# A change to a kernel

A Trainium2 kernel in raw Bass. Each change is traced through the code before it is run; then its result is given, and at the end why.

## The inputs

From the reference program:

~~~python
D_MODEL = 1024
BATCH = 1
SEQ = 512
DEPTH = 2
DEC_BATCH = 8
DEC_SEQ = 8
PAST_LEN = 512
PAGE_SIZE = 128
HEAD_DIM = 64
ML_HEADS = 4
RW_HEADS = 4
NSA_HEADS = 8
NSA_KV_HEADS = 2
NSA_GROUP = NSA_HEADS // NSA_KV_HEADS
ML_WIDTH = ML_HEADS * HEAD_DIM
RW_WIDTH = RW_HEADS * HEAD_DIM
NSA_WIDTH = NSA_HEADS * HEAD_DIM
KV_WIDTH = NSA_KV_HEADS * HEAD_DIM
MIX_WIDTH = ML_WIDTH + RW_WIDTH + NSA_WIDTH
ML_CHUNK = 64
ML_CONV = 4
ML_NORM_EPS = 1e-6
RW_LORA_W = 64
RW_LORA_A = 64
RW_LORA_G = 128
RW_GN_EPS = 64e-5
CMP_LEN = 32
CMP_STRIDE = 16
CMP_HID = 128
SEL_BLOCK = 64
SEL_TOPN = 8
WINDOW = 512
Q_BLOCK = 64
ROPE_THETA = 10000.0
D_FF = 2816
N_EXPERTS = 8
TOP_K = 2
D_EXP = 1408
RMS_EPS = 1e-6
NEG = -1e30
SEL_NEG = -1e9
FORCE_BONUS = 1e3
ML_COLS = 4 * ML_WIDTH + 2 * ML_HEADS
RW_COLS = 3 * RW_WIDTH + RW_LORA_W + RW_LORA_A + RW_LORA_G
NSA_COLS = NSA_WIDTH + 6 * KV_WIDTH + 3 * NSA_HEADS
N_IN = ML_COLS + RW_COLS + NSA_COLS
~~~

The reference program's inputs, by name, type and shape:

~~~text
x_prompt: float32 [1, 512, 1024]
x_sample: float32 [8, 8, 1024]
cache_nsa_kv: float32 [2, 40, 128, 4, 2, 64]
cache_win_kv: float32 [2, 8, 512, 2, 2, 64]
state_mlstm_C: float32 [2, 8, 4, 64, 64]
state_mlstm_n: float32 [2, 8, 4, 64]
state_mlstm_m: float32 [2, 8, 4]
state_mlstm_conv: float32 [2, 8, 3, 512]
state_rwkv_S: float32 [2, 8, 4, 64, 64]
state_rwkv_shift: float32 [2, 8, 1024]
page_table: int32 [8, 4]
norm_mix_w: float32 [2, 1024]
w_in: float32 [2, 1024, 3360]
ml_conv_w: float32 [2, 4, 512]
ml_conv_b: float32 [2, 512]
ml_b_i: float32 [2, 4]
ml_b_f: float32 [2, 4]
ml_norm_w: float32 [2, 256]
rw_mu: float32 [2, 1024]
rw_w0: float32 [2, 256]
rw_w2: float32 [2, 64, 256]
rw_a0: float32 [2, 256]
rw_a2: float32 [2, 64, 256]
rw_g2: float32 [2, 128, 256]
rw_k_k: float32 [2, 256]
rw_k_a: float32 [2, 256]
rw_r_k: float32 [2, 4, 64]
rw_ln_w: float32 [2, 256]
rw_ln_b: float32 [2, 256]
nsa_cmp_pos: float32 [2, 2, 32, 64]
nsa_cmp_w1: float32 [2, 2, 2048, 128]
nsa_cmp_w2: float32 [2, 2, 128, 64]
w_out: float32 [2, 1024, 1024]
norm_ffn_w: float32 [2, 1024]
ffn_w1: float32 [1, 1024, 2816]
ffn_w3: float32 [1, 1024, 2816]
ffn_w2: float32 [1, 2816, 1024]
moe_router: float32 [1, 1024, 8]
moe_w1: float32 [1, 8, 1024, 1408]
moe_w3: float32 [1, 8, 1024, 1408]
moe_w2: float32 [1, 8, 1408, 1024]
norm_final_w: float32 [1024]
~~~

## The kernel

This version passes the check below. Parts that the changes do not touch are left out, as marked.

~~~python
from contextlib import ExitStack
import numpy as np
import concourse.bass as bass
from concourse import mybir
F32 = mybir.dt.float32
F32R = mybir.dt.float32r
I32 = mybir.dt.int32
ALU = mybir.AluOpType
ACT = mybir.ActivationFunctionType
AX = mybir.AxisListType
P = 128
D = 1024
KD = D // P
SEQ = 512
NB = 8
TS = 8
NS_TOK = NB * TS
T = SEQ + NS_TOK
HALF = T // 2
PT = SEQ // P
TILES = [(i * P, P) for i in range(PT)] + [(SEQ, NS_TOK)]
DEPTH = 2
PAST = 512
PAGES = PAST // P
HD = 64
# ... lines 26 to 29 left out
FC = 11
NEG = -1e30
SCALE = HD ** -0.5
CQ, CK, CV, CO = 0, 2, 4, 6
CR, CWA, CRK, CRV, CG = 8, 10, 11, 13, 15
CNQ, CCK, CCV, CSK, CSV, CWK, CWV, CGATE = 16, 20, 21, 22, 23, 24, 25, 26
NCH = 27
# ... lines 37 to 121 left out
class Chain:
    def __init__(self, eng, sem):
        self.eng, self.sem, self.n = eng, sem, 0
    def __call__(self, ins, *signals):
# ... lines 126 to 128 left out
        for s in signals:
            self.eng.sem_inc(s, 1)
# ... lines 131 to 145 left out
def build(nc, A):
    with ExitStack() as ctx:
        sems = {}
        FIRST = ("mix_norm", "proj_", "w_in_", "conv_", "shift_", "f_", "exp_args", "m_rows", "rows_", "m_out", "ml_",
# ... lines 150 to 152 left out
        def S(name):
            if name not in sems:
                part = name.startswith(FIRST)
                if part or name.startswith(SECOND):
                    if used[part] == len(shared):
                        shared.append(ctx.enter_context(nc.semaphore(f"part_{len(shared)}")))
                    sems[name] = shared[used[part]]
                    used[part] += 1
                else:
                    sems[name] = ctx.enter_context(nc.semaphore(name))
            return sems[name]
# ... lines 164 to 176 left out
        cols_buf = put_at("cols_buf", NCH * T, place["cols"])
        small = put_at("small", 1400, place["small"])
        h_buf = put_at("h_buf", 5 * 2 * 256, place["h"])
        arena = put_at("arena", ARENA, place["arena"])
        page_buf = put_at("page_buf", NB * PAGES, place["page"], I32, 1)
        UNIT = FC * P
# ... lines 183 to 189 left out
        ps_buf = ctx.enter_context(nc.psum_tensor("ps_buf", [P, 8, 512], F32))
# ... lines 191 to 193 left out
        ident = tb("ident")
# ... lines 195 to 200 left out
        cols = cols_buf[:, :].rearrange("p (k t) -> p k t", t=T)
        HB = h_buf[:, :].rearrange("p (m i c) -> p m i c", m=2, i=5)
# ... lines 203 to 234 left out
        def bank(i, n=512, rows=P):
            return ps_buf[0:rows, i, 0:n]
        sync = nc.sync
# ... lines 238 to 244 stand in the diff
        rwpad = sp1.take(8, 1 + SEQ + NB * 9)
        def pad_p(pad, c, h, j, n=SEQ):
# ... lines 247 to 252 left out
        GT = sp2.take(5, P)
        qs = sp2.take(2, T)
        qmask = sp2.take(NB, NS_TOK)
        v1 = sp2.take(5, 260)
        wk = sp2.take(5, 256)
        DT = sp2.take(512)
        STb = sp2.take(512)
        Cp = sp2.take(260)
# ... lines 261 to 278 left out
        TK = tk_flat.rearrange("p (i c) -> p i c", i=5)
        XU = sp3.take(2, 256)
        S0 = sp3.take(256)
        mid = sp3.take(2, 4)
        RW_AT = (0, CR * T)
        M1 = [cols_buf[:, c:c + 1024].rearrange("p (h c) -> p h c", h=4) for c in RW_AT]
        M2 = [cols_buf[:, c + 1024:c + 2048].rearrange("p (h c) -> p h c", h=4) for c in RW_AT]
        Dm = [cols_buf[:, c + 2048:c + 2560] for c in RW_AT]
        Dt = [cols_buf[:, c + 2560:c + 3072] for c in RW_AT]
        S0s = sp3.take(2, NB, P)
        rmask = sp3.take(NB, 64)
# ... lines 290 to 294 left out
        def kr(j, i, which, n, lo=0, hi=P):
            o = 2 * TILES[i][0] + which * n
            return KR[lo:hi, j, o:o + n]
# ... lines 298 to 324 left out
        qrot = Space(cols_buf, 0, 4 * T).take(4, T)
        sp6 = Space(arena, 9 * UNIT, XL_AT)
# ... lines 327 to 333 left out
        htmp = Space(cols_buf, 2 * FC * T, NCH * T).take(2, T)
        def raw(slot, nk):
            return arena[:, slot * UNIT:slot * UNIT + nk * P]
# ... lines 337 to 346 stand in the diff
        def halves(v):
            return v.rearrange("p (a t) -> p a t", a=2)
# ... lines 349 to 353 left out
        def unit_products(slot, nk, size, xh, xl, b, before=None):
            wh = part(slot, 0, nk, size).rearrange("p (k c) -> p k c", c=P)
            wl = part(slot, 1, nk, size).rearrange("p (k c) -> p k c", c=P)
            for k in range(nk):
                if before:
                    before(k)
                for n_, (w, m) in enumerate(((wh, xh), (wh, xl), (wl, xh))):
                    f_, l_ = k == 0 and n_ == 0, k == nk - 1 and n_ == 2
# ... lines 362 to 364 left out
        def meet(eng, who):
            eng.drain().then_inc(S("phase_ended"), 1)
            meets[who] += 1
            eng.wait_ge(S("phase_ended"), 3 * meets[who])
        def norm_act(a, tag, rs, final=False):
            ac = nc.scalar
            for k in range(KD):
# ... lines 372 to 377 stand in the diff
                for k in range(KD):
                    ac.wait_ge(S(tag + "_scaled"), k + 1)
                    a(ac.copy(XH[:, k, :], ntmp[:, k % 3, :]), S(tag + "_hi"))
        def norm_pe(tag):
            for k in range(KD):
                nc.tensor.wait_ge(S(tag + "_squares"), k + 1)
                last = wide(6, tb("ones"), squares[:, k, :], k == 0, k == KD - 1)
# ... lines 385 to 400 left out
        def proj_sp(l):
            for c in range(NCH):
                if c >= 3:
                    sync.wait_ge(S("proj_split"), c - 2)
                sync.dma_start(raw(c % 3, KD), A["w_in"][l * NCH + c].rearrange("p k c -> p (k c)"))\
                    .then_inc(S(f"w_in_{c % 3}"), 16)
        def proj_hi(a, c):
# ... lines 408 to 418 stand in the diff
                if c >= 3:
                    nc.tensor.wait_ge(S("proj_out"), c - 2)
                b = 2 + 2 * (c % 3)
                unit_products(c % 2, KD, KD * P, XH, XL, b,
# ... lines 423 to 430 stand in the diff
                    proj_hi(a, c + 2)
# ... lines 432 to 434 left out
                if c < 4 or 8 <= c < 16:
                    pad, k, h = (qkpad, c, 3) if c < 4 else (rwpad, c - 8, 1)
                    a(nc.scalar.copy(pad[:, k, h:h + HALF], bank(b, HALF)))
                    a(nc.scalar.copy(pad[:, k, h + HALF:h + SEQ], bank(b + 1, rest)))
                    a(nc.scalar.copy(pad_s(pad, k, h, h), s64), S("proj_out"))
# ... lines 440 to 443 left out
                else:
                    a(nc.scalar.copy(halves(cols[:, c, :]), two(b)), S("proj_out"))
# ... lines 446 to 488 left out
        def rows_dve(v):
# ... lines 490 to 521 left out
            v(ve.tensor_tensor(til(RT), G[0:4, 0:SEQ].rearrange("p (c t) -> p c t", t=P),
                               seg12[0:4, 0, 0:4].unsqueeze(2).to_broadcast([4, 4, P]), ALU.add))
            v(ve.tensor_tensor(seg(RT), G[0:4, SEQ:T].rearrange("p (b t) -> p b t", t=TS),
                               seg12[0:4, 0, 4:12].unsqueeze(2).to_broadcast([4, NB, TS]), ALU.add), S("exp_args"))
            v(ve.tensor_copy(seg12[0:4, 2, 0:4], R[0:4, RM, P - 1:SEQ:P]))
            v(ve.tensor_copy(seg12[0:4, 2, 4:12], R[0:4, RM, SEQ + TS - 1:T:TS]), S("m_out"))
        def rows_act(a):
            ac = nc.scalar
            ac.wait_ge(S("rows_start"), 1)
            a(ac.activation(G[96:120, :], cols[64:88, CGATE, :], ACT.Sigmoid))
            ac.wait_ge(S("f_abs"), 1)
# ... lines 533 to 562 stand in the diff
                    last = pe.matmul(o, ident[0:n, 0:n], mask, start=False, stop=True)
                last.then_inc(S("ml_logd"), 1)
                for h in range(4):
                    j, f = h // 2, h % 2
                    last = pe.matmul(ps_buf[0:n, 1 + f, j * n:j * n + n], cols[64 * f:64 * f + 64, CK + j, t0:t0 + n],
                                     cols[64 * f:64 * f + 64, CQ + j, t0:t0 + n], start=True, stop=True)
# ... lines 569 to 572 left out
                else:
                    pe.wait_ge(S("ml_state"), i + 1)
                for j in range(2):
                    o = ps_buf[0:n, 3, j * 130:j * 130 + 130]
                    if i < 4:
                        pe.matmul(o, qs[:, j, t0:t0 + n], Cp[:, j * 130:j * 130 + 130], start=True, stop=False)
# ... lines 579 to 585 left out
                    for f in range(2):
                        last = pe.matmul(ps_buf[0:n, 3, j * 130 + 65 * f:j * 130 + 65 * f + 65],
                                         STb[0:n, (2 * f + j) * n:(2 * f + j) * n + n],
                                         v1[0:n, i, (2 * j + f) * 65:(2 * j + f) * 65 + 65], start=False, stop=f == 1)
                last.then_inc(S("ml_num"), 1)
                if i < 4:
                    for j in range(2):
                        last = pe.matmul(ps_buf[:, 4, j * 130:j * 130 + 130], wk[:, i, 128 * j:128 * j + 128],
                                         v1[:, i, 130 * j:130 * j + 130], start=True, stop=True)
                    last.then_inc(S("ml_add"), 1)
                else:
                    for j in range(2):
                        pe.wait_ge(S("ml_vm"), j + 1)
                        for g in range(3):
                            nb = min(3, NB - 3 * g)
                            last = pe.matmul(ps_buf[:, 4 + g, 0:nb * 130], wk[0:64, 4, 128 * j:128 * j + 128],
                                             vm[0:64, 3 * g:3 * g + nb, :], start=True, stop=True)
                        last.then_inc(S("ml_add"), 1)
        def ml_act(a):
# ... lines 605 to 611 stand in the diff
                                    bias=GT[0:n, i, h:h + 1]))
                ac.sem_inc(S("ml_D"), 1)
                if i < 4:
# ... lines 615 to 623 stand in the diff
            v(ve.tensor_copy(gates[:, 0:4, :], GT[:, 0:4, 96:120]))
            ve.wait_ge(S("ml_spread"), 1)
# ... lines 626 to 639 stand in the diff
                ve.wait_ge(S("ml_kq"), i + 1)
                ve.wait_ge(S("ml_D"), i + 1)
# ... lines 642 to 644 left out
                if i == 4:
                    ve.wait_ge(S("ml_qmask_used"), 1)
                    v(ve.tensor_tensor(qmask, qs[:, 1, SEQ:T].unsqueeze(1).to_broadcast([P, NB, NS_TOK]),
# ... lines 648 to 652 left out
                v(ve.tensor_tensor(den[0:n, 0:4], den[0:n, 0:4], GT[0:n, i, 64:68], ALU.max))
                v(ve.reciprocal(den[0:n, 4:8], den[0:n, 0:4]))
                v(ve.tensor_tensor(HB[0:n, 0, i, :].rearrange("p (h d) -> p h d", h=4), num[:, :, 0:HD],
                                   den[0:n, 4:8].unsqueeze(2).to_broadcast([n, 4, HD]), ALU.mult))
# ... lines 657 to 663 left out
                else:
# ... lines 665 to 673 left out
                    ve.sem_inc(S("ml_final"), 1)
        def rwprep_pe():
# ... lines 676 to 698 left out
            for i, (t0, n) in enumerate(TILES):
                if i >= 2:
                    pe.wait_ge(S("rw_rows_out"), i - 1)
# ... lines 702 to 707 left out
        def rwprep_act(a):
# ... lines 709 to 714 left out
            ac.sem_inc(S("rw_kk_len"), 1)
# ... lines 716 to 727 left out
            ac.sem_inc(S("rw_g_out"), 1)
# ... lines 729 to 736 left out
        def rwprep_dve(v):
# ... lines 738 to 766 left out
            ve.sem_inc(S("rw_cum"), 1)
# ... lines 768 to 792 left out
            for i, (t0, n) in enumerate(TILES):
                ve.wait_ge(S("rw_rows"), i + 1)
                b = 6 - 2 * (i % 2)
                v(ve.tensor_copy(TK[0:n, i, 0:512], ps_buf[0:n, b, 0:512]))
                v(ve.tensor_copy(TK[0:n, i, 512:768], ps_buf[0:n, b + 1, 0:256]), S("rw_rows_out"))
# ... lines 798 to 800 left out
        def rw_pe():
            pe = nc.tensor
            rounds = [0, 0]
# ... lines 804 to 811 stand in the diff
                            lo, hi = 64 * f, 64 * f + 64
                            last = pe.matmul(ps_buf[0:n, 4 * s_ + b + f, j * 2 * n:(j + 1) * 2 * n], m[lo:hi, j, t0:t0 + n],
                                             KR[lo:hi, j, 2 * t0:2 * t0 + 2 * n], start=True, stop=True)
                        last.then_inc(S(sig), 1)
                for s_, i in enumerate(group):
                    n = TILES[i][1]
                    pe.wait_ge(S("rw_D1"), i + 1)
                    for q in range(4):
                        last = pe.transpose(ps_buf[0:n, 4 * s_, q * n:q * n + n], Dt[s_][0:n, q * n:q * n + n], ident[0:n, 0:n])
                    last.then_inc(S("rw_D1T"), 1)
                n, L = TILES[group[0]][1], levels(group[0])
                for k in range(1, L):
                    for s_ in range(len(group)):
                        rounds[s_] += 1
                        pe.wait_ge(S(f"rw_level_{s_}"), rounds[s_])
                        for q in range(4):
                            last = pe.matmul(ps_buf[0:n, 4 * s_, q * n:q * n + n], M1[s_][0:n, q, 0:n],
# ... lines 829 to 841 left out
        def rw_tile_pe(i, s_):
            pe = nc.tensor
            t0, n = TILES[i]
            pe.wait_ge(S("rw_inv"), i + 1)
            if i < 4:
                pe.wait_ge(S("rw_state"), i + 1)
            else:
                pe.wait_ge(S("rw_state_in"), 16)
            for j in range(2):
                o = ps_buf[0:n, 3, P * j:P * j + P]
                if i < 4:
                    pe.matmul(o, kr(j, i, 0, n), S0[:, P * j:P * j + P], start=True, stop=False)
                else:
                    pe.wait_ge(S("rw_kmask"), j + 1)
                    for b in range(NB):
                        last = pe.matmul(o, kmask[:, b, :], S0s[:, j, b, :], start=b == 0, stop=False)
                    last.then_inc(S("rw_kmask_used"), 1)
                for f in range(2):
                    c = P * j + 64 * f
# ... lines 861 to 866 stand in the diff
                last = pe.matmul(ps_buf[0:n, 3, 256 + 64 * h:256 + 64 * h + 64], Dt[s_][0:n, q * n:q * n + n],
                                 XU[0:n, 0, 64 * h:64 * h + 64], start=True, stop=True)
            last.then_inc(S("rw_U"), 1)
# ... lines 870 to 894 stand in the diff
                    pe.wait_ge(S("rw_umask"), j + 1)
                    for g in range(2):
                        o = ps_buf[:, 2 * j + g, 0:512]
                        pe.matmul(o, TK[0:n, i, P * j:P * j + P], umask[0:n, 4 * g:4 * g + 4, :], start=True, stop=False)
# ... lines 899 to 904 stand in the diff
            rounds = [0, 0]
            for group in RW_GROUPS:
                n, L = TILES[group[0]][1], levels(group[0])
                mask = tb("rwp" if n == P else "rws", n)[:, 0:2 * n].unsqueeze(1).to_broadcast([n, 2, 2 * n])
                def lev(k):
                    return tb("lev", n)[:, P * k:P * k + n].unsqueeze(1).to_broadcast([n, 4, n])
# ... lines 911 to 916 left out
                for s_, i in enumerate(group):
                    ve.wait_ge(S("rw_prods"), i + 1)
                    masked(M1, s_, 0)
                    v(ve.tensor_tensor(q4(Dt[s_]), M1[s_][0:n, :, 0:n], lev(0), ALU.mult))
# ... lines 921 to 948 left out
                ve.sem_inc(S("rw_inv"), 1)
                if pair:
                    grow(2, Dt, 1, S("rw_inv"))
                for i in group:
                    rw_tile_dve(v, i)
        def rw_tile_dve(v, i):
            ve = nc.vector
            t0, n = TILES[i]
            def spread(dst, j, which, sig):
                v(ve.tensor_tensor(dst, kr(j, 4, which, 64).unsqueeze(1).to_broadcast([P, NB, 64]),
                                   tb("segbt").rearrange("p (b t) -> p b t", b=NB), ALU.mult), S(sig))
            if i == 4:
                spread(kmask, 0, 0, "rw_kmask")
                spread(rmask, 0, 1, "rw_rmask")
                ve.wait_ge(S("rw_kmask_used"), 1)
# ... lines 964 to 982 stand in the diff
                        ve.wait_ge(S("rw_add"), 1)
                    for m, src in ((umask, XU[0:64, 1, P * j:P * j + P]), (vmask, TK[0:64, 4, 512 + P * j:512 + P * j + P])):
                        v(ve.tensor_tensor(m[0:64], src.unsqueeze(1).to_broadcast([64, NB, P]),
                                           tb("segsb", 64).unsqueeze(2).to_broadcast([64, NB, P]), ALU.mult))
                    ve.sem_inc(S("rw_umask"), 1)
                ve.wait_ge(S("rw_add"), 2)
                for j in range(2):
                    for g in range(2):
                        w = S0s[:, j, 4 * g:4 * g + 4, :]
                        v(ve.tensor_tensor(w, w, ps_buf[:, 2 * j + g, 0:512].rearrange("p (b c) -> p b c", b=4), ALU.add))
                    v(ve.tensor_tensor(S0s[:, j], S0s[:, j], prod[:, j, 4:12].unsqueeze(2).to_broadcast([P, NB, P]), ALU.mult))
                ve.sem_inc(S("rw_final"), 1)
        def head_norm_var(v, m):
            ve = nc.vector
            hb = h_buf[:, 1280 * m:1280 * m + 1280].rearrange("p (g d) -> p g d", d=HD)
# ... lines 998 to 1000 left out
            v(ve.tensor_tensor(hb, hb, mean.unsqueeze(2).to_broadcast([P, 20, HD]), ALU.subtract))
# ... lines 1002 to 1004 left out
        def head_norm_scale(v, m):
            ve = nc.vector
            hb = h_buf[:, 1280 * m:1280 * m + 1280].rearrange("p (g d) -> p g d", d=HD)
            var = n64b[:, 20 * m:20 * m + 20]
            ve.wait_ge(S("hn_root"), m + 1)
            v(ve.reciprocal(var, var))
# ... lines 1011 to 1016 stand in the diff
                for j in range(2):
# ... lines 1018 to 1030 left out
            a(nc.scalar.activation(var, var, ACT.Sqrt), S("hn_root"))
        def hn_pe():
            pe = nc.tensor
            for m in range(2):
                pe.wait_ge(S("hn_done"), m + 1)
                for j in range(2):
                    for i, (t0, n) in enumerate(TILES):
                        b = 2 * (2 * (1 - m) + j)
                        o = ps_buf[:, b, t0:t0 + n] if i < 4 else ps_buf[:, b + 1, 0:n]
                        last = pe.transpose(o, HB[0:n, m, i, P * j:P * j + P], ident[0:n, 0:n])
                    last.then_inc(S("hn_T"), 1)
        ROPED = [(CNQ, 0), (CNQ + 1, 1), (CNQ + 2, 2), (CNQ + 3, 3), (CSK, None), (CWK, None)]
        def cmp_pe():
            pe = nc.tensor
            for r_, (c, _) in enumerate(ROPED):
# ... lines 1046 to 1050 left out
            for w, c in enumerate((CSV, CWV)):
                for i, (t0, n) in enumerate(TILES):
                    o = ps_buf[0:n, 2 * w, i * P:i * P + P] if i < 4 else ps_buf[0:n, 2 * w + 1, 0:P]
                    last = pe.transpose(o, cols[:, c, t0:t0 + n], ident)
# ... lines 1055 to 1083 left out
        def cmp_act(a):
# ... lines 1085 to 1093 left out
            ac.sem_inc(S("at_vrows_out"), 1)
# ... lines 1095 to 1102 left out
        def cmp_dve(v):
# ... lines 1104 to 1117 left out
            for j in range(2):
# ... lines 1119 to 1122 left out
                ve.sem_inc(S("cmp_in"), 1)
# ... lines 1124 to 1151 left out
        def at_pe():
            pe = nc.tensor
            def scores(u):
                i, br, g, h = UNITS[u]
                t0, n, b = P * i, width(u), u % 3
# ... lines 1157 to 1230 left out
        def at_dve(v):
            ve = nc.vector
            for s_ in range(NU + 5):
# ... lines 1234 to 1257 left out
                if ends_branch(s_ - 4):
# ... lines 1259 to 1264 left out
                    for g in range(2):
                        dst = oacc[:, i, :, 64 * g:64 * g + 64]
                        src = ps_buf[:, 5 + br, 256 * g:256 * g + 256].rearrange("p (h d) -> p h d", h=4)
# ... lines 1268 to 1273 left out
                    ve.sem_inc(S("at_acc"), 1)
# ... lines 1275 to 1280 left out
        def sa_pe():
# ... lines 1282 to 1299 left out
            def turn(u):
# ... lines 1301 to 1305 left out
                pe.transpose(ps_buf[0:64, 5, 0:P], Sb[:, u % 3, SEQ:T], ident).then_inc(S("sa_T"), 1)
# ... lines 1307 to 1377 left out
        def sa_dve(v):
# ... lines 1379 to 1423 left out
            for g in range(2):
                v(ve.tensor_tensor(osamp[:, :, 64 * g:64 * g + 64],
                                   ps_buf[:, 7, 128 * g:128 * g + 128].rearrange("p (q d) -> p q d", q=2),
                                   sgate[:, :, g, 0].unsqueeze(2).to_broadcast([P, 2, HD]), ALU.mult))
# ... lines 1428 to 1440 left out
            for q in range(2):
# ... lines 1442 to 1453 stand in the diff
                    nc.scalar.wait_ge(S("wo_x"), k - 1)
                a(nc.scalar.copy(split_v[:, k % 2, :], hmix[:, k, :]), S("wo_x_hi"))
                if k < 3:
                    wo_hi(a, k)
# ... lines 1458 to 1471 stand in the diff
                if c >= 3:
                    nc.tensor.wait_ge(S("wo_out"), c - 2)
                b = 2 * (c % 3)
                unit_products(c % 3, KD, UNIT, XH, XL, b,
# ... lines 1476 to 1544 left out
        def nk_of(u):
            return KD if u < 2 * FC else FC
        def ex_sp(e):
            for u in range(NUN):
                sync.wait_ge(S("g_raw_free"), e * NUN + (u + 1))
                src = A["w13"][e * 2 * FC + u] if u < 2 * FC else A["w2"][e * KD + (u - 2 * FC)]
                sync.dma_start(raw(u % 3, nk_of(u)), src).then_inc(S(f"g_raw_in_{u % 3}"), 16)
        def ex_act(a, e):
            ac = nc.scalar
# ... lines 1554 to 1560 stand in the diff
                    ac.wait_ge(S("g_h"), e * FC + (f + 1))
                    a(ac.activation(halves(sg[:, f % 2, :]), two(0), ACT.Silu), S("g_silu"))
# ... lines 1563 to 1569 stand in the diff
                pe.wait_ge(S("g_w_ready"), e * NUN + (u + 1))
                if u < 2 * FC:
# ... lines 1572 to 1576 left out
                    unit_products(u % 3, KD, UNIT, XH, XL, 2 * w)\
# ... lines 1578 to 1608 left out
        def iteration_ends(eng, tag):
            eng.drain().then_inc(S(tag + "_arrived"), 1)
            eng.wait_ge(S(tag + "_go"), 1)
            eng.sem_inc(S(tag + "_left"), 1)
        def clear(tag):
# ... lines 1614 to 1627 left out
            sync.sem_inc(S(tag + "_go"), 1)
# ... lines 1629 to 1642 left out
        with nc.Block() as block:
            @block.vector
            def _(eng):
# ... lines 1646 to 1649 left out
                eng.sem_inc(S("g_out_free"), FREE_OUT)
                eng.sem_inc(S("g_h"), 2)
                with eng.Fori(0, DEPTH) as l:
# ... lines 1653 to 1674 left out
                    meet(eng, "dve")
# ... lines 1676 to 1681 left out
            def _(eng):
                a = Chain(eng, S("act_chain"))
                eng.wait_ge(S("g_in"), 80)
                with eng.Fori(0, DEPTH) as l:
                    eng.wait_ge(S("small_in"), 48)
                    norm_act(a, "mix_norm", rstd)
                    proj_act(a)
                    meet(eng, "act")
                    rows_act(a)
# ... lines 1691 to 1696 stand in the diff
                    meet(eng, "act")
                    at_act(a)
                    meet(eng, "act")
                    sa_act(a)
                    meet(eng, "act")
# ... lines 1702 to 1708 stand in the diff
                    iteration_ends(eng, "layer")
                norm_act(Chain(eng, S("g_chain_act")), "g_fin", rstd, final=True)
            @block.gpsimd
            def _(eng):
# ... lines 1713 to 1718 stand in the diff
                        ex_pool(Chain(eng, S("g_chain_ex_pool")), e + 2 * l)
                        eng.sem_clear(S("g_chain_ex_pool"))
                    iteration_ends(eng, "layer")
            @block.tensor
            def _(eng):
                eng.wait_ge(S("g_in"), 80)
                eng.sem_inc(S("g_unit_done"), FREE_PARTS)
                with eng.Fori(0, DEPTH) as l:
                    norm_pe("mix_norm")
                    proj_pe()
                    meet(eng, "pe")
                    ml_pe()
                    meet(eng, "pe")
# ... lines 1732 to 1750 left out
            def _(eng):
                eng.dma_start(tab[:, :], A["tab"]).then_inc(S("g_in"), 16)
                eng.dma_start(x, A["x"]).then_inc(S("g_in"), 16)
                eng.dma_start(router, A["router"]).then_inc(S("g_in"), 16)
                eng.dma_start(nfin, A["nfin"]).then_inc(S("g_in"), 16)
                eng.dma_start(page_buf[:, :], A["pages"]).then_inc(S("g_in"), 16)
                eng.sem_inc(S("g_raw_free"), FREE_RAW)
                with eng.Fori(0, DEPTH) as l:
                    one = lambda name, k: A[name][bass.ds(k, 1)]
                    def ld(dst, name, k, sem):
                        eng.dma_start(dst, A[name][k]).then_inc(S(sem), 16)
# ... lines 1762 to 1767 left out
                    eng.dma_start(A["o_state"][l], state_out).then_inc(S("state_outs"), 16)
                    eng.wait_ge(S("phase_ended"), 3)
# ... lines 1770 to 1772 left out
                    eng.dma_start(A["o_m"][l], seg12[0:4, 2, :]).then_inc(S("ml_outs"), 16)
                    eng.wait_ge(S("ml_final"), 1)
                    eng.dma_start(A["o_Cp"][l], Cp).then_inc(S("ml_outs"), 16)
                    eng.dma_start(A["o_Cs"][l], Cs.rearrange("p j b c -> p (j b c)")).then_inc(S("ml_outs"), 16)
                    eng.wait_ge(S("phase_ended"), 6)
# ... lines 1778 to 1786 left out
                    eng.dma_start(A["o_Sp"][l], S0).then_inc(S("rw_outs"), 16)
                    eng.dma_start(A["o_Ss"][l], S0s.rearrange("p j b c -> p (j b c)")).then_inc(S("rw_outs"), 16)
# ... lines 1789 to 1793 left out
                    eng.dma_start(A["o_kv"][l], cols[:, CCK:CCK + 4, :]).then_inc(S("kv_outs"), 16)
                    eng.dma_start(A["o_wkv"][l], cols[:, CWK:CWK + 2, :]).then_inc(S("kv_outs"), 16)
                    eng.wait_ge(S("phase_ended"), 9)
                    for q in range(2):
                        for b in range(4):
                            w = l * NB + 4 * q + b
                            eng.dma_start(wkq[q][:, b, :], A["win_k"][w]).then_inc(S(f"qwin_{q}"), 16)
                            eng.dma_start(wvq[q][:, b, :, :], A["win_v"][w].rearrange("(c p) d -> p c d", p=P))\
                                .then_inc(S(f"qwin_{q}"), 16)
                    for b in range(NB):
                        for c in range(PAGES):
                            k = b * PAGES + c
                            pg = eng.value_load(page_buf[0:1, k:k + 1], min_val=0, max_val=POOL - 1)
                            eng.dma_start(skq[b // 4][:, b % 4, P * c:P * c + P],
# ... lines 1808 to 1814 stand in the diff
                    with eng.Fori(0, experts(l)) as e:
                        ex_sp(e + 2 * l)
                    clear("layer")
                for k in range(KD):
                    eng.wait_ge(S("g_fin_done"), k + 1)
                    eng.dma_start(A["o_y"][k], hmix[:, k, :]).then_inc(S("g_y"), 16)
# ... lines 1821 to 1851 left out
    cols = np.array(in_columns())
# ... lines 1853 to 1922 left out
def unpack(r):
# ... lines 1924 to 1931 left out
    Cp = r["o_Cp"].reshape(DEPTH, P, 2, 1, 130)
# ... lines 1933 to 1955 left out
def kernel(**inputs):
# ... lines 1957 to 1960 left out
    A = {}
    for name, a in arrays.items():
        A[name] = nc.dram_tensor("d_" + name, a.shape, mybir.dt.from_np(a.dtype), kind="ExternalInput").ap()
    for name, shape in OUTS.items():
        A[name] = nc.dram_tensor("d_" + name, shape, F32, kind="ExternalOutput").ap()
# ... lines 1966 to 1968 left out
~~~

## The check

Each version is built for the chip and then run in the instruction-level simulator with its race detector on. The run must end, and the outputs must be finite and agree with the reference within bounds. A version can fail by a data race, a semaphore race, a deadlock, NaN or inf, wrong values, a read of memory that it has not written, or a refusal by the build. The simulator fills memory that was never written with NaN and refuses most reads of bytes that still belong to an earlier tile. The race detector takes semaphore waits and drains, with what follows from them, as order. Queue order serves between TensorE's matmuls and transposes, except in the row-tile case below; on another engine it does not order a compute instruction's write after an earlier compute instruction's read, whatever the distance. It also counts as data races, when nothing orders them, two engines on one PSUM bank and 32-partition quadrant, reads included; two matmuls from different row tiles of one tiling mode into one bank and quadrant; and two Pool instructions in which different Q7 cores both read or both write the same 16 partitions, the cores being counted from each operand's start partition. A wait on an engine's compute instruction covers its earlier compute instructions. Most reads of SBUF or PSUM bytes last written under another tensor's name are refused, padding included.

## Change 1, to the kernel above

~~~diff
--- before.py
+++ after.py
@@ -238,7 +238,7 @@
         hsp = Space(h_buf, 0, 2560)
         rstd = hsp.take(T)
         ntmp = hsp.take(3, T)
-        squares = cols_buf[:, 0:KD * T].rearrange("p (k t) -> p k t", t=T)
+        squares = cols_buf[:, 4 * T:(4 + KD) * T].rearrange("p (k t) -> p k t", t=T)
         split_v = split_buf[:, :].rearrange("p (k t) -> p k t", t=T)
         sp1 = Space(arena, 3 * UNIT + 2 * 2 * KD * P, XL_AT)
         qkpad = sp1.take(4, 3 + SEQ + NB * 11)
@@ -337,10 +337,10 @@
         def part(slot, which, nk, size=UNIT):
             a = (2 * slot + which) * size
             return whl_buf[:, a:a + nk * P]
-        def split_hi(a, slot, rslot, nk, size, *sig):
-            a(nc.scalar.copy(part(slot, 0, nk, size), raw(rslot, nk)), *sig)
-        def split_lo(g, slot, rslot, nk, size, *sig):
-            g(nc.gpsimd.tensor_tensor(part(slot, 1, nk, size), raw(rslot, nk), part(slot, 0, nk, size).bitcast(F32),
+        def split_hi(a, slot, src, nk, size, *sig):
+            a(nc.scalar.copy(part(slot, 0, nk, size), src), *sig)
+        def split_lo(g, slot, src, nk, size, *sig):
+            g(nc.gpsimd.tensor_tensor(part(slot, 1, nk, size), src, part(slot, 0, nk, size).bitcast(F32),
                                       ALU.subtract), *sig)
         def two(b, rows=P):
             return ps_buf[0:rows, b:b + 2, 0:HALF]
@@ -372,6 +372,9 @@
                 if tag == "ffn_norm":
                     ac.wait_ge(S("wo_out"), k + 1)
                 a(ac.activation(squares[:, k, :], x[:, k, :], ACT.Square), S(tag + "_squares"))
+            if tag == "mix_norm":
+                for c in range(2):
+                    proj_hi(a, c)
             ac.wait_ge(S(tag + "_mean"), 1)
             a(ac.activation(rs, rs, ACT.Sqrt), S(tag + "_root"))
             if not final:
@@ -408,11 +411,11 @@
             nc.scalar.wait_ge(S(f"w_in_{c % 3}"), 16 * (c // 3 + 1))
             if c >= 2:
                 nc.scalar.wait_ge(S("proj_done"), c - 1)
-            split_hi(a, c % 2, c % 3, KD, KD * P, S("proj_hi"))
+            split_hi(a, c % 2, raw(c % 3, KD), KD, KD * P, S("proj_hi"))
         def proj_pool(g):
             for c in range(NCH):
                 nc.gpsimd.wait_ge(S("proj_hi"), c + 1)
-                split_lo(g, c % 2, c % 3, KD, KD * P, S("proj_split"))
+                split_lo(g, c % 2, raw(c % 3, KD), KD, KD * P, S("proj_split"))
         def proj_pe():
             for c in range(NCH):
                 nc.tensor.wait_ge(S("proj_split"), c + 1)
@@ -423,8 +426,6 @@
                               (lambda k: nc.tensor.wait_ge(S("mix_norm_done"), k + 1)) if c == 0 else None)\
                     .then_inc(S("proj_done"), 1)
         def proj_act(a):
-            for c in range(2):
-                proj_hi(a, c)
             for c in range(NCH):
                 nc.scalar.wait_ge(S("proj_done"), c + 1)
                 if c + 2 < NCH:
@@ -533,30 +534,42 @@
             a(ac.activation(R[0:4, RL, :], R[0:4, RT, :], ACT.Exp, scale=-1.0), S("f_exp"))
             ac.wait_ge(S("f_one"), 1)
             a(ac.activation(R[0:4, RL, :], R[0:4, RL, :], ACT.Ln), S("f_ln"))
+            ac.wait_ge(S("ml_clear"), 1)
+            for i, (t0, n) in enumerate(TILES):
+                ac.wait_ge(S("ml_kv"), i + 1)
+                a(ac.copy(wk[0:n, i, :], ps_buf[0:n, KV_BANK[i], 0:256]))
+                a(ac.copy(v1[0:n, i, :].rearrange("p (h d) -> p h d", h=4)[:, :, 0:HD],
+                          ps_buf[0:n, KV_BANK[i], 256:512].rearrange("p (h d) -> p h d", h=4)), S("ml_kv_out"))
             ac.wait_ge(S("exp_args"), 1)
             a(ac.activation(G[64:68, :], R[0:4, RM, :], ACT.Exp, scale=-1.0))
             a(ac.activation(R[0:4, RI, :], R[0:4, RI, :], ACT.Exp))
             a(ac.activation(seg12[0:4, 1, :], seg12[0:4, 1, :], ACT.Exp))
             a(ac.activation(G[32:36, :], R[0:4, RT, :], ACT.Exp), S("rows_done"))
+        KV_BANK = (2, 3, 4, 5, 7)
+        def ml_pool(g):
+            nc.gpsimd.wait_ge(S("phase_ended"), 3)
+            g(nc.gpsimd.memset(v1, 1.0))
+            g(nc.gpsimd.memset(Cp, 0.0))
+            g(nc.gpsimd.memset(h_buf[:, :], 0.0), S("ml_clear"))
         def ml_pe():
             pe = nc.tensor
+            for i, (t0, n) in enumerate(TILES):
+                for c in range(4):
+                    last = pe.transpose(ps_buf[0:n, KV_BANK[i], c * P:c * P + P], cols[:, CK + c, t0:t0 + n], ident)
+                last.then_inc(S("ml_kv"), 1)
             pe.wait_ge(S("rows_done"), 1)
             for i, (t0, n) in enumerate(TILES):
                 last = pe.transpose(ps_buf[0:n, i // 4, (i % 4) * P:(i % 4) * P + P], G[:, t0:t0 + n], ident)
             last.then_inc(S("ml_cols"), 1)
+            pe.wait_ge(S("ml_kv_out"), 5)
             for j in range(2):
                 wide(2 + 2 * j, pairsel(j), R[0:4, RI, :])
                 last = pe.matmul(ps_buf[:, 6, 12 * j:12 * j + 12], pairsel(j), seg12[0:4, 1, :], start=True, stop=True)
             last.then_inc(S("ml_spread"), 1)
             for i, (t0, n) in enumerate(TILES):
-                pe.wait_ge(S("ml_spread_out") if i == 0 else S("ml_kv_out"), 1 if i == 0 else i)
-                for c in range(4):
-                    last = pe.transpose(ps_buf[0:n, 7, c * P:c * P + P], cols[:, CK + c, t0:t0 + n], ident)
-                last.then_inc(S("ml_kv"), 1)
-            for i, (t0, n) in enumerate(TILES):
                 mask = tb("mlp" if n == P else "mls", n)[:, 0:n]
                 if i == 0:
-                    pe.wait_ge(S("ml_kv_out"), 5)
+                    pe.wait_ge(S("ml_spread_out"), 1)
                 for h in range(4):
                     o = ps_buf[0:n, 0, h * n:h * n + n]
                     pe.matmul(o, onehot(h, n), R[0:4, RU, t0:t0 + n], start=True, stop=False)
@@ -605,7 +618,7 @@
             ac = nc.scalar
             for i, (t0, n) in enumerate(TILES):
                 ac.wait_ge(S("ml_logd"), i + 1)
-                ac.wait_ge(S("ml_kv_out"), 5)
+                ac.wait_ge(S("ml_spread_out"), 1)
                 for h in range(4):
                     idx = (h % 2) * 2 + h // 2
                     a(ac.activation(DT[0:n, idx * n:idx * n + n], ps_buf[0:n, 0, h * n:h * n + n], ACT.Exp,
@@ -615,9 +628,8 @@
                     ac.wait_ge(S("ml_S"), i + 1)
         def ml_dve(v):
             ve = nc.vector
-            v(ve.memset(Cp, 0.0))
-            v(ve.memset(v1, 1.0))
-            v(ve.memset(h_buf[:, :], 0.0), S("ml_state"))
+            ve.wait_ge(S("ml_clear"), 1)
+            ve.sem_inc(S("ml_state"), 1)
             ve.wait_ge(S("ml_cols"), 1)
             v(ve.tensor_copy(GT[:, 0:4, :], bank(0).rearrange("p (i c) -> p i c", c=P)))
             v(ve.tensor_copy(GT[0:64, 4, :], ps_buf[0:64, 1, 0:P]))
@@ -626,14 +638,10 @@
             for j in range(2):
                 v(ve.tensor_tensor(halves(qs[:, j, :]), halves(cols[:, CQ + j, :]), two(2 + 2 * j), ALU.mult))
             v(ve.tensor_copy(decb, ps_buf[:, 6, 0:24].rearrange("p (j c) -> p j c", j=2)), S("ml_spread_out"))
+            ve.wait_ge(S("ml_kv_out"), 5)
             for i, (t0, n) in enumerate(TILES):
-                ve.wait_ge(S("ml_kv"), i + 1)
-                v(ve.tensor_tensor(wk[0:n, i, :].rearrange("p (h d) -> p h d", h=4),
-                                   ps_buf[0:n, 7, 0:256].rearrange("p (h d) -> p h d", h=4),
-                                   GT[0:n, i, 32:36].unsqueeze(2).to_broadcast([n, 4, HD]), ALU.mult))
-                v(ve.tensor_copy(v1[0:n, i, :].rearrange("p (h d) -> p h d", h=4)[:, :, 0:HD],
-                                 ps_buf[0:n, 7, 256:512].rearrange("p (h d) -> p h d", h=4)), S("ml_kv_out"))
-            for i, (t0, n) in enumerate(TILES):
+                rows_k = wk[0:n, i, :].rearrange("p (h d) -> p h d", h=4)
+                v(ve.tensor_tensor(rows_k, rows_k, GT[0:n, i, 32:36].unsqueeze(2).to_broadcast([n, 4, HD]), ALU.mult))
                 if i == 4:
                     v(ve.tensor_tensor(qmask, qs[:, 0, SEQ:T].unsqueeze(1).to_broadcast([P, NB, NS_TOK]),
                                        tb("segbt").rearrange("p (b t) -> p b t", b=NB), ALU.mult), S("ml_qmask"))
@@ -804,8 +812,11 @@
             for group in RW_GROUPS:
                 for s_, i in enumerate(group):
                     t0, n = TILES[i]
-                    if s_:
-                        pe.wait_ge(S("rw_tile" if group[0] else "rw_rows_out"), group[0] or len(TILES))
+                    if s_ and group[0]:
+                        pe.wait_ge(S("rw_tile"), group[0])
+                        pe.wait_ge(S("rw_state"), group[0] + 1)
+                    if s_ and not group[0]:
+                        pe.wait_ge(S("rw_rows_out"), len(TILES))
                     for b, m, sig in ((0, nbt, "rw_prods"), (2, kht, "rw_prods2")):
                         for h in range(4):
                             j, f = h // 2, h % 2
@@ -861,6 +872,25 @@
                     last = pe.matmul(ps_buf[0:n, 3, c:c + 64], M2[s_][0:n, 2 * f + j, 0:n], TK[0:n, i, 512 + c:512 + c + 64],
                                      start=False, stop=f == 1)
             last.then_inc(S("rw_X"), 1)
+            pe.wait_ge(S("rw_inv"), i + 1 if s_ or i == 4 else i + 2)
+            if i:
+                pe.wait_ge(S("rw_tile"), i)
+            for j in range(2):
+                o = ps_buf[0:n, 4 + j, 0:P]
+                if i < 4:
+                    pe.matmul(o, kr(j, i, 1, n), S0[:, P * j:P * j + P], start=True, stop=False)
+                else:
+                    pe.wait_ge(S("rw_rmask"), j + 1)
+                    for b in range(NB):
+                        last = pe.matmul(o, rmask[:, b, :], S0s[:, j, b, :], start=b == 0, stop=False)
+                    last.then_inc(S("rw_rmask_used"), 1)
+                for f in range(2):
+                    c = P * j + 64 * f
+                    pe.matmul(ps_buf[0:n, 4 + j, 64 * f:64 * f + 64], M2[s_][0:n, 2 * f + j, n:2 * n],
+                              TK[0:n, i, 512 + c:512 + c + 64], start=False, stop=False)
+                if i < 4:
+                    pe.matmul(ps_buf[:, 6 + j, 0:P], TK[0:n, i, 256 + P * j:256 + P * j + P],
+                              TK[0:n, i, 512 + P * j:512 + P * j + P], start=True, stop=False)
             pe.wait_ge(S("rw_X_out"), i + 1)
             for h in range(4):
                 q = (h % 2) * 2 + h // 2
@@ -870,25 +900,14 @@
             pe.wait_ge(S("rw_U_out"), i + 1)
             if i < 4:
                 for j in range(2):
-                    o = ps_buf[:, 7, 256 + P * j:256 + P * j + P]
-                    pe.matmul(o, TK[0:n, i, P * j:P * j + P], XU[0:n, 1, P * j:P * j + P], start=True, stop=False)
-                    pe.matmul(o, TK[0:n, i, 256 + P * j:256 + P * j + P], TK[0:n, i, 512 + P * j:512 + P * j + P],
-                              start=False, stop=True)
-            for j in range(2):
-                o = ps_buf[0:n, 7, P * j:P * j + P]
-                if i < 4:
-                    pe.matmul(o, kr(j, i, 1, n), S0[:, P * j:P * j + P], start=True, stop=False)
-                else:
-                    pe.wait_ge(S("rw_rmask"), j + 1)
-                    for b in range(NB):
-                        last = pe.matmul(o, rmask[:, b, :], S0s[:, j, b, :], start=b == 0, stop=False)
-                    last.then_inc(S("rw_rmask_used"), 1)
+                    last = pe.matmul(ps_buf[:, 6 + j, 0:P], TK[0:n, i, P * j:P * j + P],
+                                     XU[0:n, 1, P * j:P * j + P], start=False, stop=True)
+                last.then_inc(S("rw_state_add"), 1)
+            for j in range(2):
                 for f in range(2):
                     c = P * j + 64 * f
-                    pe.matmul(ps_buf[0:n, 7, c:c + 64], M1[s_][0:n, 2 * f + j, n:2 * n], XU[0:n, 1, c:c + 64],
-                              start=False, stop=False)
-                    last = pe.matmul(ps_buf[0:n, 7, c:c + 64], M2[s_][0:n, 2 * f + j, n:2 * n],
-                                     TK[0:n, i, 512 + c:512 + c + 64], start=False, stop=f == 1)
+                    last = pe.matmul(ps_buf[0:n, 4 + j, 64 * f:64 * f + 64], M1[s_][0:n, 2 * f + j, n:2 * n], XU[0:n, 1, c:c + 64],
+                                     start=False, stop=f == 1)
             last.then_inc(S("rw_y"), 1)
             if i == 4:
                 for j in range(2):
@@ -899,6 +918,10 @@
                         last = pe.matmul(o, TK[0:n, i, 256 + P * j:256 + P * j + P], vmask[0:n, 4 * g:4 * g + 4, :],
                                          start=False, stop=True)
                     last.then_inc(S("rw_add"), 1)
+        def rw_act(a):
+            for i, (t0, n) in enumerate(TILES):
+                nc.scalar.wait_ge(S("rw_y"), i + 1)
+                a(nc.scalar.copy(HB[0:n, 1, i, :].rearrange("p (j c) -> p j c", j=2), ps_buf[0:n, 4:6, 0:P]), S("rw_tile"))
         def rw_dve(v):
             ve = nc.vector
             v(ve.memset(S0, 0.0), S("rw_state"))
@@ -964,19 +987,21 @@
                 spread(kmask, 1, 0, "rw_kmask")
             ve.wait_ge(S("rw_X"), i + 1)
             v(ve.tensor_copy(XU[0:n, 0, :], ps_buf[0:n, 3, 0:256]), S("rw_X_out"))
-            ve.wait_ge(S("rw_U"), i + 1)
-            v(ve.tensor_copy(XU[0:n, 1, :], ps_buf[0:n, 3, 256:512]), S("rw_U_out"))
             if i == 4:
                 ve.wait_ge(S("rw_rmask_used"), 1)
                 spread(rmask, 1, 1, "rw_rmask")
-            ve.wait_ge(S("rw_y"), i + 1)
+            ve.wait_ge(S("rw_U"), i + 1)
+            v(ve.tensor_copy(XU[0:n, 1, :], ps_buf[0:n, 3, 256:512]), S("rw_U_out"))
             if i < 4:
-                v(ve.tensor_tensor(S0, S0, ps_buf[:, 7, 256:512], ALU.add))
+                ve.wait_ge(S("rw_state_add"), i + 1)
+                v(ve.tensor_tensor(S0.rearrange("p (j c) -> p j c", j=2), S0.rearrange("p (j c) -> p j c", j=2),
+                                   ps_buf[:, 6:8, 0:P], ALU.add))
                 for j in range(2):
                     w = S0[:, P * j:P * j + P]
                     v(ve.scalar_tensor_tensor(w, w, ups[:, j, i:i + 1], tb("onesbd"), ALU.mult, ALU.mult),
                       *([S("rw_state")] if j else []))
-            v(ve.tensor_copy(HB[0:n, 1, i, :], ps_buf[0:n, 7, 0:256]), S("rw_tile"))
+            else:
+                ve.wait_ge(S("rw_y"), 5)
             if i == 4:
                 for j in range(2):
                     if j:
@@ -1011,6 +1036,7 @@
             v(ve.tensor_tensor(hb, hb, var.unsqueeze(2).to_broadcast([P, 20, HD]), ALU.mult), S("hn_done"))
         def hn_dve(v):
             ve = nc.vector
+            ve.wait_ge(S("rw_tile"), len(TILES))
             head_norm_var(v, 1)
             head_norm_scale(v, 1)
             for m in range(2):
@@ -1442,12 +1468,14 @@
                 for h in range(4):
                     v(ve.tensor_copy(hmix[:, 4 + h, SEQ + 32 * q:SEQ + 32 * q + 32].rearrange("p (b t) -> p b t", t=TS),
                                      ps_buf[:, 6, P * q:P * q + P].rearrange("p (b i t) -> p b i t", i=4, t=TS)[:, :, h, :]))
+        def wo_raw(slot):
+            return cols_buf[:, slot * KD * P:(slot + 1) * KD * P]
         def wo_sp(l):
             for c in range(KD):
-                if c >= 3:
-                    sync.wait_ge(S("wo_split"), c - 2)
-                sync.dma_start(raw(c % 3, KD), A["w_out"][l * KD + c].rearrange("p k c -> p (k c)"))\
-                    .then_inc(S(f"w_out_{c % 3}"), 16)
+                if c >= 2:
+                    sync.wait_ge(S("wo_split"), c - 1)
+                sync.dma_start(wo_raw(c % 2), A["w_out"][l * KD + c].rearrange("p k c -> p (k c)"))\
+                    .then_inc(S(f"w_out_{c % 2}"), 16)
         def wo_act(a):
             for k in range(KD):
                 if k >= 2:
@@ -1458,14 +1486,14 @@
             for c in range(3, KD):
                 wo_hi(a, c)
         def wo_hi(a, c):
-            nc.scalar.wait_ge(S(f"w_out_{c % 3}"), 16 * (c // 3 + 1))
+            nc.scalar.wait_ge(S(f"w_out_{c % 2}"), 16 * (c // 2 + 1))
             if c >= 3:
                 nc.scalar.wait_ge(S("wo_done"), c - 2)
-            split_hi(a, c % 3, c % 3, KD, UNIT, S("wo_hi"))
+            split_hi(a, c % 3, wo_raw(c % 2), KD, UNIT, S("wo_hi"))
         def wo_pool(g):
             for c in range(KD):
                 nc.gpsimd.wait_ge(S("wo_hi"), c + 1)
-                split_lo(g, c % 3, c % 3, KD, UNIT, S("wo_split"))
+                split_lo(g, c % 3, wo_raw(c % 2), KD, UNIT, S("wo_split"))
         def wo_pe():
             for c in range(KD):
                 nc.tensor.wait_ge(S("wo_split"), c + 1)
@@ -1554,7 +1582,7 @@
             for u in range(NUN):
                 ac.wait_ge(S(f"g_raw_in_{u % 3}"), e * (16 * NUN // 3) + 16 * (u // 3 + 1))
                 ac.wait_ge(S("g_unit_done"), e * NUN + (u + 1))
-                split_hi(a, u % 3, u % 3, nk_of(u), UNIT, S("g_w_hi"))
+                split_hi(a, u % 3, raw(u % 3, nk_of(u)), nk_of(u), UNIT, S("g_w_hi"))
                 if u >= 3 and u % 2 == 1 and (u - 3) // 2 < FC:
                     f = (u - 3) // 2
                     ac.wait_ge(S("g_unit_done"), e * NUN + (2 * f + 1 + FREE_PARTS))
@@ -1563,7 +1591,7 @@
         def ex_pool(g, e):
             for u in range(NUN):
                 nc.gpsimd.wait_ge(S("g_w_hi"), e * NUN + (u + 1))
-                split_lo(g, u % 3, u % 3, nk_of(u), UNIT, S("g_w_ready"), S("g_raw_free"))
+                split_lo(g, u % 3, raw(u % 3, nk_of(u)), nk_of(u), UNIT, S("g_w_ready"), S("g_raw_free"))
         def ex_pe(e):
             pe = nc.tensor
             for u in range(NUN):
@@ -1691,6 +1719,7 @@
                     ml_act(a)
                     meet(eng, "act")
                     rwprep_act(a)
+                    rw_act(a)
                     hn_act(a, 1)
                     iteration_ends(eng, "half")
                     cmp_act(a)
@@ -1702,7 +1731,7 @@
                     wo_act(a)
                     norm_act(a, "ffn_norm", rstd)
                     rt_act(a)
-                    meet(eng, "act")
+                    eng.drain().then_inc(S("phase_ended"), 1)
                     with eng.Fori(0, experts(l)) as e:
                         ex_act(Chain(eng, S("g_chain_ex_act")), e + 2 * l)
                         eng.sem_clear(S("g_chain_ex_act"))
@@ -1713,6 +1742,7 @@
                 g = Chain(eng, S("pool_chain"))
                 with eng.Fori(0, DEPTH) as l:
                     proj_pool(g)
+                    ml_pool(g)
                     iteration_ends(eng, "half")
                     wo_pool(g)
                     with eng.Fori(0, experts(l)) as e:
@@ -1808,7 +1838,7 @@
                                           A["pages_k"][l * POOL + pg]).then_inc(S(f"qpages_{b}"), 16)
                             eng.dma_start(svq[b // 4][:, b % 4, c, :],
                                           A["pages_v"][l * POOL + pg]).then_inc(S(f"qpages_{b}"), 16)
-                    eng.wait_ge(S("phase_ended"), 15)
+                    eng.wait_ge(S("phase_ended"), 12)
                     wo_sp(l)
                     eng.wait_ge(S("state_outs"), 16)
                     eng.wait_ge(S("wo_split"), KD)
~~~

### Trace

1. The diff, in order.
- `squares` moves to cols_buf elements 2304..6912 (4T = 4·576).
- `split_hi`/`split_lo` take a source view.
- `norm_act` issues `proj_hi` 0 and 1 between the squares and the mean; `proj_act` loses them.
- `rows_act` waits `ml_clear` and copies k/v rows from banks 2,3,4,5,7 into `wk` and `v1`, signalling `ml_kv_out`.
- `ml_pool` takes the memsets of `v1`, `Cp`, `h_buf`.
- `ml_pe` transposes k/v first; waits move to `ml_kv_out` 5 and `ml_spread_out`.
- `ml_act`/`ml_dve`: waits change; `wk` is scaled in place.
- `rw_pe`: waits before s_=1 products; y goes to banks 4,5, the state sum to 6,7, partly issued early; new `rw_state_add`.
- `rw_act` copies y to HB and signals `rw_tile`; `rw_dve` and `hn_dve` waits change.
- `wo_raw`: two slots at cols_buf 0..2048; sync starts at `phase_ended` 12.
- Act's last meet becomes a drain with an increment and no wait.

2. Early `proj_hi`. Could act stall the norm for ever? It waits `w_in_0`/`w_in_1` ≥ 16, and sync issues c = 0..2 without a wait. The c = 0 and 1 calls skip `proj_done`. The parts written belonged to the previous layer's experts, which `iteration_ends(eng, "layer")` closes. The count of `proj_hi` still reaches 27.

3. `squares`. PE reads them in `norm_pe`; the first cols writes in `proj_act` follow `proj_done`, and that increment comes after `norm_pe` in PE program order. For ffn_norm, `squares[:, 0]` is written at `wo_out` 1, while `wo_raw` slots remain live until the last split; 0..2048 and 2304..6912 are disjoint.

4. k/v transposes. They run after PE's first meet, so act's proj copies from those banks are drained. Is `cols[:, CK + c]` final at phase 3? Act has no stage between `proj_act` and its meet; the convolution's lines are left out and are not guessed at. Tile 4 writes `ps_buf[0:64, 7, ...]`, 512 columns in all, one bank per tile. `wide(2 + 2 * j, ...)` reuses banks 2..5 after `pe.wait_ge(S("ml_kv_out"), 5)`.

5. Memsets on Pool. Operands start at partition 0, so the same Q7 cores own the same partitions in all three. `ml_clear` on the last one covers the earlier two. Pool waits `phase_ended` ≥ 3; no engine can add a fourth before all three have arrived, so three distinct arrivals are required. `h_buf`'s old readers (rstd, ntmp) are drained there. Act fills `v1` only after `ml_clear`, so the ones stay in column 64 of each head. The DVE waits `ml_clear` before `ve.sem_inc(S("ml_state"), 1)`, so PE's read of `Cp` follows.

6. Circular wait in the rows? Act waits `ml_kv` before `exp_args`; PE produces `ml_kv` without needing `rows_done`, and Pool needs only phase 3. The DVE's `exp_args` needs act's `f_ln`, issued earlier. The chain is acyclic.

7. Rest of ml. Bank 0 is rewritten by the first log-decay product after `ml_spread_out` 1, which covers the DVE's GT copies; bank 2 was read for `qs` before the same signal. DVE scales `wk` for tile i before it waits `ml_kq` and writes STb; PE's state product for tile i comes after the numerator product using STb. That STb wait is in left-out lines, but the numerator already required it.

8. rw banks, tiles 0 and 1 (s_ = 0, 1). Tile 0 waits `rw_inv` 2. DVE does `sem_inc` to 1, then `grow(2, Dt, 1, S("rw_inv"))` to 2, before any `rw_tile_dve`; so banks 4..7 of s_=1 are released and the DVE does not need tile 0 first. Tile 1 waits 2, tile 2 waits 4, tile 3 waits 4, tile 4 waits 5; the total is 5.

9. Reuse of 4..7. Tile 1 writes banks 4,5 after `rw_tile` 1 (act has read) and 6,7 after `rw_state` 2 at the top. Group (2,3), s_=1, waits `rw_tile` 2 and `rw_state` 3; the initial memset gives 1 and tiles 0 and 1 give 3. Tile 4 stays in banks 0..3 for products and waits `rw_tile` 4 for banks 4,5.

10. Accumulation. For i < 4, bank 4+j holds one group: `start=True` over 0:P, then four adds, two per 64-column half. Bank 6+j likewise: the k·v product starts it, the U product ends it. Per the Trainium skill's PSUM page, a start clears written bits over the whole bank in its quadrants; no second start enters these banks while a group is open. The U products start only in bank 3, whose X has been read at `rw_X_out`.

11. DVE no longer waits `rw_y` for i < 4. Can the next XU write pass PE's y reads? `XU[.., 0]` of tile 1 waits `rw_X` 2, incremented after tile 0's y matmuls in PE order. The Trainium skill states matmuls complete in program order. `XU[.., 1]` waits `rw_U`, later still. S0 is updated after `rw_state_add` i+1, which follows both S0 reads of tile i. M1 and Dt are rewritten after the next `rw_prods`.

12. Tile 4. PE waits `rw_rmask` 2 before `rw_X_out` 5. DVE: X wait (already incremented), copy, `rw_rmask_used` 1, second spread, then `rw_U`. PE's first rmask half needs only the first spread, so nothing cycles. `rw_y` 5 guards the umask writes.

13. HB and `hn_dve`: act's HB writes follow `ml_clear`; the wait for `rw_tile` 5 covers all copies before the variance.

14. `wo`. c = 2 waits `wo_split` 1, c = 7 waits 6: slot c−2 is split by then. Semaphore targets: c = 6 and 7 need 64. Sync issued every sa page load before `wo_sp`, so blocking there starves nobody.

15. Meets on act: proj 3, ml 6, cmp 9, at 12, sa 15. So weights now land in cols 0..2048 during sa. That is the lower part of `qrot = Space(cols_buf, 0, 4 * T)`. Does sa still read qrot's sample columns (512..576, 1088..1152, 1664..1728)? The sa reads and any earlier gather are left out. No printed line shows such a read; this question remains open.

16. Act's dropped wait. Its first expert splits write parts used by `wo_pe`; ffn_norm waited `wo_out` 8, past those reads. PE still meets at 18, since act supplies its increment. `sg` writes wait `g_unit_done` above FREE_PARTS, after PE's meet. Sync's arena loads follow `wo_split` 8, hence act's sa meet.

17. Weighing. The printed counts, banks and buffers all close. The riskiest new access is the `wo_raw` DMA over qrot's bytes in the sa phase, ordered after the at phase by `eng.wait_ge(S("phase_ended"), 12)`; a hidden sa read there would be a data race. With none printed, the forecast is that the version passes.

Verdict before the run: it passes the check (chance of passing: 71 in 100).

### Result

The version failed with a data race.

~~~text
PsumBankConflict: PSUM bank conflict (core 0): PE WRITE(ps_buf) and the earlier Activation READ(ps_buf) both use PSUM bank 4, partitions 0-31, and nothing orders them: the earlier instruction is Activation instruction #160 and engine PE is only synchronized with Activation instructions through #159.
Prior Instruction I-3256 : ACT TensorCopy wait:S[part_72]>=5 out=[dt.float32@h_buf_54_set+2304:[[2560, 64], [1, 256]]] in=[dt.float32@ps_buf_set+2048:[[4096, 64], [512, 2], [1, 128]]]  update:S[act_chain]++1
Current Instruction I-7241 :  PE Matmult wait:S[part_46]>=1 out=[dt.float32@ps_buf_set+2048:[[4096, 128], [1, 128]]] in=[dt.float32@tab_49_set:[[6374, 128], [1, 128]], dt.float32@h_buf_54_set:[[2560, 128], [1, 128]]] start_tensor_calc=True stop_tensor_calc=True is_transpose=True tile_size=(128, 128) tile_position=(0, 0) 
~~~

## Trying a fix

The PE write takes `h_buf` at offset 0, which is `HB[0:n, 0, 0, 0:128]`, through `ident` into bank 4. It is the first transpose of `hn_pe`: for m = 0 and j = 0, b = 2 * (2 * 1 + 0) = 4. Its wait, `hn_done` 1, concerns the m half of `HB`. Activation instruction #160 is the tile 4 copy of `rw_act`, gated by `rw_y` 5, reading 64 partitions of banks 4 and 5. PE last waited for `rw_tile` 4, hence #159. The change moved y from bank 7 to `ps_buf[0:n, 4 + j, ...]` and its reader to act; `hn_dve` received a wait for `rw_tile` 5, `hn_pe` none. PE needs that wait before its first transpose. Tile 3's DVE reads of banks 6 and 7 are already behind `rw_X_out` 5.

~~~diff
--- before.py
+++ after.py
@@ -1058,4 +1058,5 @@
         def hn_pe():
             pe = nc.tensor
+            pe.wait_ge(S("rw_tile"), len(TILES))
             for m in range(2):
                 pe.wait_ge(S("hn_done"), m + 1)
~~~

`rw_tile` reaches 5 only when act's tile 4 copy has completed, so banks 4 and 5 are free at the first transpose. The copy needs only `rw_y` 5, which PE increments in `rw_pe`, so no cycle should arise provided `hn_pe` follows it, as is likely. No count changes. The remaining risk lies later, in what this stop hid: the `wo_raw` loads over the low part of `qrot` from `phase_ended` 12, beside sa reads that are not printed. Chance of passing: 77 in 100.

The patched version passed the check.

The pass confirms that the missing order between act's fifth copy and `hn_pe` was the fault. The wait cures it and keeps every part of the change; it gives up only the overlap of the m = 0 transposes with that copy, which on banks 4 and 5 was the conflict itself. The feared `wo_raw` loads raised no report. The patched version was not run on a chip. The printed code shows no other place to mend.

## Why change 1 failed

The deciding rule is the check's: two engines on one PSUM bank and quadrant need an order, reads included. The Trainium skill's PSUM page makes it real: simultaneous access raises `PSUM_COLLISION` and can return wrong reads. An early transpose could also overwrite y. A chip is exposed to harm when the timings meet.

Before the change, the DVE copied y out of bank 7 ahead of its `umask` writes, so PE's `rw_umask` wait covered that read.

The trace in hindsight. No step visited `hn_pe`. Step 9 stopped where tile 4 "waits `rw_tile` 4 for banks 4,5", which covers tile 3's copy, and did not look for the next writer after tile 4's own copy. Step 13 is right that the `hn_dve` wait covers all copies before the variance, but that orders the DVE, and PE's m = 0 trip does not depend on it. Step 17 is false where it says that the printed counts, banks and buffers "all close", and it named the `wo_raw` DMA as the riskiest access instead.

The printed code pointed to this, although the m = 0 call of `head_norm_scale` stands in left-out lines. In its printed lines `hn_dve` calls only `head_norm_scale(v, 1)`, which waits `hn_root` 2, so it is likely that the first `hn_done` comes without the new wait for `rw_tile` 5. The message bears this out: the PE write waited for `hn_done` 1 and was still not ordered after Activation instruction #160.

Moving the copy to act took it out of what `rw_umask` covers, since the DVE gives that signal after its own `rw_y` wait and not after act's copy. Step 11 looked at the DVE's lost waits and weighed XU, S0, M1 and Dt, but not the reader that had moved.

Step 15's open `wo_raw` question was not touched by the repair, and the patched version passed the check.

To carry over. When a PSUM read moves to another engine or to other banks, find the next access to those banks by another engine after the last trip, in the following stage too, and check that it is ordered after the new reader's last read, by a wait of its own or through a chain of waits that includes that read.
